# A change to a kernel

A Trainium2 kernel in raw Bass. Each change is traced through the code before it is run; then its result is given, and at the end why.

## The inputs

From the reference program:

~~~python
D_MODEL = 1024
BATCH = 1
SEQ = 1024
DEPTH = 1
CHUNK = 64
D_MIX = D_MODEL
POOL_WIDTH = D_MIX // 2
POOL_WINDOWS = (2, 4, 8, 16)
POOL_GROUPS = len(POOL_WINDOWS)
POOL_CH = POOL_WIDTH // POOL_GROUPS
HEAD_DIM = 64
N_Q_HEADS = (D_MIX - POOL_WIDTH) // HEAD_DIM
N_KV_HEADS = 2
Q_PER_KV = N_Q_HEADS // N_KV_HEADS
WINDOW = 128
N_WIN_CHUNKS = WINDOW // CHUNK
D_FF = 4 * D_MODEL
Q_WIDTH = N_Q_HEADS * HEAD_DIM
KV_WIDTH = N_KV_HEADS * HEAD_DIM
IN_WIDTH = POOL_WIDTH + Q_WIDTH + 2 * KV_WIDTH
NORM_EPS = 1e-6
MASK_VALUE = -1e30
kernel_name = "hybrid_pool_swa_sink_alibi_trunk"
_drawn_inputs = setup_inputs
def setup_inputs(seed: int = 0) -> dict:
    key = jax.random.key(seed)
    ks = jax.random.split(key, 12)
    f32 = jnp.float32
    x = jax.random.normal(ks[0], (BATCH, SEQ, D_MODEL), f32)
    norm1_g = 1.0 + 0.05 * jax.random.normal(ks[1], (DEPTH, D_MODEL), f32)
    w_in = jax.random.normal(ks[2], (DEPTH, D_MODEL, IN_WIDTH), f32) * D_MODEL ** -0.5
    pool_w = jax.random.normal(ks[3], (DEPTH, POOL_GROUPS, POOL_CH, POOL_CH), f32) * POOL_CH ** -0.5
    pool_scale = 1.0 + 0.1 * jax.random.normal(ks[4], (DEPTH, POOL_WIDTH), f32)
    q_norm_g = 1.0 + 0.05 * jax.random.normal(ks[5], (DEPTH, HEAD_DIM), f32)
    k_norm_g = 1.0 + 0.05 * jax.random.normal(ks[6], (DEPTH, HEAD_DIM), f32)
    sinks = 0.5 * jax.random.normal(ks[7], (DEPTH, N_Q_HEADS), f32)
    w_out = jax.random.normal(ks[8], (DEPTH, D_MIX, D_MODEL), f32) * D_MIX ** -0.5
    norm2_g = 1.0 + 0.05 * jax.random.normal(ks[9], (DEPTH, D_MODEL), f32)
    w_up = jax.random.normal(ks[10], (DEPTH, D_MODEL, D_FF), f32) * D_MODEL ** -0.5
    w_down = jax.random.normal(ks[11], (DEPTH, D_FF, D_MODEL), f32) * D_FF ** -0.5
    return {"x": x, "norm1_g": norm1_g, "w_in": w_in, "pool_w": pool_w,
            "pool_scale": pool_scale, "q_norm_g": q_norm_g, "k_norm_g": k_norm_g,
            "sinks": sinks, "w_out": w_out, "norm2_g": norm2_g,
            "w_up": w_up, "w_down": w_down}
def setup_inputs(seed=0):
    import zlib
    import numpy as np
    out = dict(_drawn_inputs(seed))
    spreads = {}
    factors = {'q_norm_g': 7.525, 'k_norm_g': 7.373, 'sinks': 8.0}
    for name, (base, spread) in spreads.items():
        noise = np.random.default_rng([zlib.crc32(name.encode()), seed]).standard_normal(out[name].shape)
        drawn = base * np.exp(spread * noise) if base else spread * noise
        out[name] = __import__('jax').numpy.asarray(drawn.astype(out[name].dtype))
    for name, factor in factors.items():
        out[name] = (out[name] * factor).astype(out[name].dtype)
    return out
~~~

## The kernel

This version passes the check below. Parts that the changes do not touch are left out, as marked.

~~~python
import concourse.bass as bass
from concourse import mybir
from contextlib import ExitStack
F32 = mybir.dt.float32
F32R = mybir.dt.float32r
BF16 = mybir.dt.bfloat16
ALU = mybir.AluOpType
ACT = mybir.ActivationFunctionType
AX = mybir.AxisListType
P = 128
BANK = 512
HI, LO = 0, 1
def hybrid_trunk(nc, x, x_T, columns, w_in, pool_w, w_out, norm2_g, w_up, w_down, out):
    SEQ, D = x.shape[1], x.shape[2]
    IN_W = w_in.shape[2]
    GROUPS = pool_w.shape[1]
    POOL_W = GROUPS * P
    HD = 64
    NQ = (IN_W - POOL_W - 2 * P) // HD
    D_FF = w_up.shape[2]
    CHUNK = HD
    Q_W = NQ * HD
    KT = D // P
    NT = SEQ // P
    NCH = 2 * NT
    PAIRS = NQ // 2
    WINDOWS = [2 << g for g in range(GROUPS)]
    HALO = WINDOWS[-1]
    EPS = 1e-6
    MASK = -1e30
    NF = D_FF // P
    NCK = NF // 2
    HALF = SEQ // 2
    KH = KT // 2
    ORDER = [h * KH + m for m in range(KH) for h in range(2)]
    assert KT == 8 and NT == 8 and PAIRS == 4 and IN_W == POOL_W + Q_W + 2 * P and D == 2 * BANK
    x_t = x[0].rearrange("(t p) d -> t p d", p=P)
    out_t = out[0].rearrange("(t p) d -> t p d", p=P)
# ... lines 39 to 42 left out
    x1_keep = nc.dram_tensor("x1_keep", [NT, P, D], F32, kind="Internal").ap()
    h_keep = nc.dram_tensor("h_keep", [7, NCK, P, HALF], F32, kind="Internal").ap()
    with ExitStack() as ctx:
        def sem(name):
            return ctx.enter_context(nc.semaphore(name))
        base = nc.sbuf_base + -nc.sbuf_base % 64
        def place(name, kb, shape, dtype):
            t = nc.alloc_sbuf_tensor_at(name, shape, dtype, offset=base + kb * 1024)
            return t[tuple(slice(None) for _ in shape)]
        X_AT = {(0, 1): 0, (0, 0): 16, (1, 0): 32, (1, 1): 48}
        xs = {q: place(f"xs{q[0]}{q[1]}", kb, [P, 2, KH, HALF], F32R) for q, kb in X_AT.items()}
        def act(part, kh, t, parts=slice(0, P)):
            return xs[kh, t // KH][parts, part, :, (t % KH) * P:(t % KH + 1) * P]
        def act_f(part, kh, t, parts=slice(0, P)):
            return act(part, kh, t, parts).bitcast(F32)
        WGT = 2 * KT * IN_W
# ... lines 59 to 61 left out
        FREE = 16320
        mem = place("mem", 144, [P, FREE], F32)
        at = [0]
        def take(words):
            a = at[0]
            at[0] += words
            assert at[0] <= FREE
            return a
        def view(a, words):
            return mem[:, a:a + words]
        KV_W = 2 * P
        UB = HALO + P
# ... lines 74 to 103 left out
        W_OUT_SLOT = [0, 1, 2, 3, 4, 0, 1, 4]
        dist = view(a_ws, P)
        resid = ([view(a_x + i * D, D) for i in range(2)] + [view(a_A + i * D, D) for i in range(2)]
                 + [view(a_B + i * D, D) for i in range(4)])
# ... lines 108 to 110 left out
        cols = small(KT + GROUPS + 2 + PAIRS)
# ... lines 112 to 115 left out
        NH = NQ + 2
# ... lines 117 to 135 left out
        s_op = [place(f"s_op{i}", kb, [P, 2, 2, HALF], F32R) for i, kb in enumerate((16, 0, 136))]
        b_op = [place(f"b_op{i}", kb, [P, 2, 2, BANK], F32R) for i, kb in enumerate((24, 8, 128))]
        b_sum = [place(f"b_sum{i}", kb, [P, 2, BANK], F32) for i, kb in enumerate((184, 188))]
        bank = [ctx.enter_context(nc.psum_tensor(f"bank{i}", [P, BANK], F32)) for i in range(8)]
        KV_B, Q_B, U_B = 2, 3, 4
        XT_B = [[5, 6], [1, 7]]
        UT_B, QT_B, KT_B = 0, 1, 7
        MIX_B, SC_B, OUT_B = 0, [5, 6], 7
        TOK_B = [2, 3, 4, 0]
# ... lines 145 to 150 left out
        stored = sem("stored")
# ... lines 152 to 172 left out
        mix_done, mix_hi, mix_lo = sem("mix_done"), sem("mix_hi"), sem("mix_lo")
        scores_done, biased, max_ready, negmax_ready, gap_ready = (sem(n) for n in (
            "scores_done", "biased", "max_ready", "negmax_ready", "gap_ready"))
        exp_done, denom_ready, inv_ready, probs_ready = (sem(n) for n in (
            "exp_done", "denom_ready", "inv_ready", "probs_ready"))
        pT_done, pT_copied, pv_done, att_hi, att_lo = (sem(n) for n in (
            "pT_done", "pT_copied", "pv_done", "att_hi", "att_lo"))
        tok_done, tok_added = sem("tok_done"), sem("tok_added")
        w_hi, w_lo = sem("w_hi"), sem("w_lo")
        w_diff_ready, w_one_ready, w_two_ready, w_four_ready = (sem(n) for n in (
            "w_diff_ready", "w_one_ready", "w_two_ready", "w_four_ready"))
        b12_kept, t_step, t_hi, t_lo = sem("b12_kept"), sem("t_step"), sem("t_hi"), sem("t_lo")
        up_done, act_read, dve_read = sem("up_done"), sem("act_read"), sem("dve_read")
        relu_done, h_ready, h_sum = sem("relu_done"), sem("h_ready"), sem("h_sum")
        op_hi, op_lo, b_summed = sem("op_hi"), sem("op_lo"), sem("b_summed")
        dn_group, dn_done, dn_evac = sem("dn_group"), sem("dn_done"), sem("dn_evac")
        KV_COLS, Q_COLS, U_COLS = slice(POOL_W + Q_W, IN_W), slice(POOL_W, POOL_W + Q_W), slice(0, POOL_W)
        PIECES = {0: (KV_COLS, Q_COLS, U_COLS), 1: (slice(POOL_W, IN_W), U_COLS)}
        def w_pieces(k):
            return PIECES.get(k, (slice(0, IN_W),))
        def w_count(k, cols=U_COLS):
            done = sum(len(w_pieces(j)) for j in range(k))
            return done + 1 + min(i for i, c in enumerate(w_pieces(k)) if c.start <= cols.start and cols.stop <= c.stop)
        NTOK = 2 * NT
        FIRST_XT = [(0, 0), (0, 1), (1, 0), (1, 1)]
        UP = ("M1", "M7", "M6", "M4", "M5", "M2", "M3")
        X_OP = {"M1": xs[0, 0], "M2": xs[1, 0], "M3": xs[1, 1], "M7": xs[0, 1], **t_op}
        SEQ = ([(c, m) for c in range(2) for m in ("M1", "M2")] + [(c, "M7") for c in range(2)]
               + [(0, "M6"), (0, "M4"), (0, "M5"), (1, "M6"), (0, "M3"), (1, "M4"), (1, "M5"), (2, "M1"), (1, "M3")]
               + [(c, m) for c in range(2, NCK) for m in UP if (c, m) != (2, "M1")])
        N_UP = len(SEQ)
        PQR = ((3, 5, 2), (0, 6, 4))
        A22, E, A11, C, DD, SA, SB, A12, A21 = range(9)
        def h_row(c, h):
            return h_set[c % 2][:, h, :] if h < 7 else h_mid[:, h - 7, :]
        def done_at(c, m):
            return SEQ.index((c, m)) + 1
        def act_at(c, m):
            return sum(1 for d in SEQ[:done_at(c, m)] if d[1] in ("M1", "M7", "M6", "M3"))
        def xt_bank(T, i):
            return bank[XT_B[T % 2][i]]
        def xT_count(T, i):
            return FIRST_XT.index((T, i)) + 1 if T < 2 else 2 * T + i + 1
        def weight_block(n):
            c, m = SEQ[n]
            r = raw[c % 2]
            return {"M1": r[:, 0:KH, 0:P], "M6": r[:, 0:KH, 0:P], "M2": r[:, KH:KT, 0:P], "M3": r[:, KH:KT, 0:P],
                    "M5": r[:, 0:KH, P:2 * P], "M4": r[:, KH:KT, P:2 * P], "M7": w_diff[c % 2]}[m]
        DOWN = ((SA, "B11", None, None, ((1, 0, ALU.add), (1, 1, ALU.subtract))),
                (SB, "B11", "B12", ALU.add, ((1, 1, ALU.add),)),
                (A11, "B12", "B22", ALU.subtract, ((0, 1, ALU.add), (1, 1, ALU.add))),
                (C, "B22", None, None, ((0, 0, ALU.subtract), (0, 1, ALU.add))),
                (DD, "B11", "B22", ALU.add, ((0, 0, ALU.add), (1, 1, ALU.add))),
                (A22, "B21", "B11", ALU.subtract, ((0, 0, ALU.add), (1, 0, ALU.add))),
                (E, "B21", "B22", ALU.add, ((0, 0, ALU.add),)))
        SUMMED = [p for p in range(7) if DOWN[p][2]]
        NG = NCK // 2
        DOWN_BANK = ((3, 5, 2, 1), (0, 6, 4, 7))
        def group_rows(q, g):
            return d_raw[q][:, 2 * g:2 * g + 2, :]
        def tile(t):
            return slice(t * P, (t + 1) * P)
        block = ctx.enter_context(nc.Block())
        @block.sync
        def _(sp):
            def load_xT(t):
                if t >= 2:
                    sp.wait_ge(xT_lo, xT_count(t - 2, 1))
                sp.dma_start(xT_slot[t % 2], x_T[t]).then_inc(xT_in[t % 2], 16)
            def load_x(t):
                if t >= 1:
                    sp.wait_ge(sumsq_ready, t)
                sp.dma_start(x_tok, x_t[t]).then_inc(x_tok_in, 16)
            def load_w_in(k):
                if k >= 6:
                    sp.wait_ge(w_in_lo, w_count(k - 6))
                sp.dma_start(w_in_stage[k % 6], w_in_k[k]).then_inc(w_in_in[k % 6], 16)
            def load_w_out(k):
                slot = W_OUT_SLOT[k]
                if slot in W_OUT_SLOT[:k]:
                    sp.wait_ge(rows_lo, W_OUT_SLOT.index(slot) + 1)
                dst, done = w_out_stage[slot], w_out_in[slot]
                if k < KT // 2:
                    sp.dma_start(dst, w_out_k[k]).then_inc(done, 16)
                else:
                    for s in range(2):
                        r = POOL_W + (s * PAIRS + k - KT // 2) * HD
                        sp.dma_start(dst[s * HD:(s + 1) * HD, :], w_out[0, r:r + HD, :]).then_inc(done, 16)
            def load_raw(c):
                sp.dma_start(raw[c % 2], w_up_k[:, :, c * 2 * P:(c + 1) * 2 * P]).then_inc(raw_in[c % 2], 16)
            def keep_x1(t):
                sp.wait_ge(tok_added, 2 * t + 2)
                sp.dma_start(x1_keep[ORDER[t]], resid[t]).then_inc(x1_kept[t // 2], 16)
            def keep_h(c):
                sp.wait_ge(h_sum, 5 * c + 3)
                sp.dma_start(h_keep[0:5, c].rearrange("i p n -> p i n"), h_set[c % 2][:, 0:5, :]).then_inc(h_first_kept[c % 2], 16)
                sp.wait_ge(h_sum, 5 * c + 5)
                sp.dma_start(h_keep[5:7, c].rearrange("i p n -> p i n"), h_set[c % 2][:, 5:7, :]).then_inc(h_rest_kept[c % 2], 16)
# ... lines 271 to 284 left out
            def load_d(q, g):
                i, k = int(q[1]) - 1, int(q[2]) - 1
                js = slice(2 * g, 2 * g + 2)
                sp.dma_start(d_raw[q][:, js, :], w_down_i[i][:, js, k * BANK:(k + 1) * BANK]).then_inc(d_in[q][g], 16)
            def bring_x1(t):
                sp.dma_start(resid[t], x1_keep[t]).then_inc(x1_back[t // KH], 16)
            def store_out(i, k):
                for st in range(KH):
                    t = KH * i + st
                    sp.dma_start(out_t[t][:, k * BANK:(k + 1) * BANK],
                                 resid[t][:, k * BANK:(k + 1) * BANK]).then_inc(stored, 16)
            load_xT(0)
            for k in range(6):
# ... lines 298 to 321 left out
            for t in range(2):
                sp.dma_start(resid[t], x_t[ORDER[t]]).then_inc(resid_in[t], 16)
            sp.wait_ge(uT_done, NT)
            sp.wait_ge(kT_done, NT)
            sp.wait_ge(values_ready, NT)
            for t in range(2, 4):
                sp.dma_start(resid[t], x_t[ORDER[t]]).then_inc(resid_in[t], 16)
            sp.wait_ge(mix_done, NT)
            sp.wait_ge(scores_done, 2 * NT)
            sp.wait_ge(biased, 2 * NT)
            sp.dma_start(norm2_row, norm2_g.to_broadcast([P, D])).then_inc(norm2_in, 16)
            for t in range(4, NT):
                sp.dma_start(resid[t], x_t[ORDER[t]]).then_inc(resid_in[t], 16)
            sp.wait_ge(pv_done, NT)
            load_raw(0)
# ... lines 337 to 358 left out
            for G in range(5, 7 * NG):
# ... lines 360 to 365 left out
                if G == 5:
                    for i in range(2):
                        sp.wait_ge(h_rest_kept[i], 16 * NCK // 2)
                        sp.wait_ge(h_first_kept[i], 16 * NCK // 2)
                    for m in range(KH):
                        sp.wait_ge(x1_kept[m], 32)
                if 5 <= G < 9:
                    bring_x1(KH + G - 5)
                if 10 <= G < 18:
                    load_d("B22", G - 10)
                if 15 <= G < 19:
                    bring_x1(G - 15)
                if 26 <= G < 34:
                    sp.wait_ge(b_summed, 2 * NG)
                    load_d("B21", G - 26)
                if G == 4 * NG + 6:
                    sp.wait_ge(dn_evac, 4 * 4)
                    store_out(0, 1)
                if G == 5 * NG + 6:
                    sp.wait_ge(dn_evac, 5 * 4)
                    store_out(1, 1)
                if G == 6 * NG + 6:
                    sp.wait_ge(dn_evac, 6 * 4)
                    store_out(1, 0)
            for st in range(KH):
                sp.wait_ge(dn_evac, 6 * 4 + st + 1)
                sp.dma_start(out_t[st][:, 0:BANK], resid[st][:, 0:BANK]).then_inc(stored, 16)
            sp.wait_ge(stored, 16 * NTOK)
        @block.gpsimd
        def _(pool):
            nc.gpsimd.memset(ident, 0.0).then_inc(setup_pool, 1)
            nc.gpsimd.memset(minus_half, -0.5).then_inc(setup_pool, 1)
            pool.wait_ge(setup_pool, 2)
            nc.gpsimd.affine_select(out=ident, in_=ident, compare_op=ALU.not_equal, fill=1.0, base=0,
                                    pattern=[[-1, P]], channel_multiplier=1).then_inc(setup_pool, 1)
            for s in range(2):
                pool.wait_ge(setup_pool, 3 + s)
                nc.gpsimd.iota(dist[s * HD:(s + 1) * HD, :], [[-1, P]], base=CHUNK, channel_multiplier=1,
                               allow_small_or_imprecise_dtypes=True).then_inc(setup_pool, 1)
            pool.wait_ge(setup_pool, 5)
            nc.gpsimd.iota(edge, [[0, GROUPS], [1, HALO]], base=1, channel_multiplier=0,
                           allow_small_or_imprecise_dtypes=True).then_inc(setup_pool, 1)
            pool.wait_ge(setup_pool, 6)
            def inverse_rms(T):
                pool.wait_ge(sumsq_ready, T + 1)
                nc.gpsimd.tensor_scalar(out=var[:, T:T + 1], in0=ssq[:, T:T + 1], scalar1=1.0 / D, scalar2=EPS,
                                        op0=ALU.mult, op1=ALU.add).then_inc(var_ready, 1)
                pool.wait_ge(var_ready, T + 1)
                nc.gpsimd.tensor_tensor(out=rinv[:, T:T + 1], in0=var[:, T:T + 1], in1=minus_half[:, 0:1],
                                        op=ALU.pow).then_inc(rinv_ready, 1)
            def window_sums(t):
# ... lines 417 to 423 left out
                for n, (dst, d0, src, s0, g0, shift) in enumerate(sums):
# ... lines 425 to 427 left out
                    nc.gpsimd.tensor_tensor(out=dst[:, d0:d0 + cnt, lo:UB], in0=src[:, s0:s0 + cnt, lo:UB],
                                            in1=src[:, s0:s0 + cnt, lo - shift:UB - shift],
                                            op=ALU.add).then_inc(win_step, 1)
            def head_squares(t):
                pool.wait_ge(q_copied, t + 1)
                pool.wait_ge(kv_copied, t + 1)
                qk = qkv[:, 0:Q_W + P]
                nc.gpsimd.tensor_tensor(out=squares, in0=qk, in1=qk, op=ALU.mult).then_inc(squares_ready, 1)
            def head_inverse_rms(t):
                pool.wait_ge(h_ssq_ready, t + 1)
                nc.gpsimd.tensor_scalar(out=h_var, in0=h_ssq, scalar1=1.0 / HD, scalar2=EPS,
                                        op0=ALU.mult, op1=ALU.add).then_inc(h_var_ready, 1)
                pool.wait_ge(h_var_ready, t + 1)
                nc.gpsimd.tensor_tensor(out=h_rinv, in0=h_var, in1=minus_half, op=ALU.pow).then_inc(h_rinv_ready, 1)
            def weight_sums(c, first=True, last=True):
                r = raw[c % 2]
                w11, w12, w21, w22 = (r[:, k:k + KH, f:f + P] for f in (0, P) for k in (0, KH))
                if first:
# ... lines 446 to 449 left out
                    pool.wait_ge(w_diff_ready, c + 1)
                    nc.gpsimd.tensor_tensor(out=w21, in0=w21, in1=w22, op=ALU.add).then_inc(w_one_ready, 1)
                if last:
                    pool.wait_ge(w_one_ready, c + 1)
# ... lines 454 to 479 left out
            def down_sum(G):
                p, g = divmod(G, NG)
                _, qa, qb, op, _ = DOWN[p]
                pool.wait_ge(d_in[qa][g], 16)
                pool.wait_ge(d_in[qb][g], 16)
                if G == SUMMED[0] * NG:
                    for i in range(2):
                        pool.wait_ge(h_first_kept[i], 16 * NCK // 2)
                pool.wait_ge(op_lo, 2 * (G - 1))
                nc.gpsimd.tensor_tensor(out=b_sum[G % 2], in0=group_rows(qa, g), in1=group_rows(qb, g),
                                        op=op).then_inc(b_summed, 1)
# ... lines 491 to 496 left out
        def _(sc):
            def sum_squares(T, src):
                if T >= 1:
                    sc.wait_ge(sumsq_ready, T)
                nc.scalar.activation(junk, src, ACT.Square, accum_out=ssq[:, T:T + 1]).then_inc(sumsq_ready, 1)
            def sum_squares_x(t):
                sc.wait_ge(x_tok_in, 16 * (t + 1))
                sum_squares(t, x_tok)
            def sum_squares_x1(t):
                sc.wait_ge(tok_added, 2 * t + 2)
                sum_squares(NT + t, resid[t])
            def x_high(t, halves=range(2)):
                for i in halves:
                    sc.wait_ge(xT_in[t % 2], 16 * (t // 2 + 1))
                    nc.scalar.activation(act(HI, i, t), xT_slot[t % 2][:, KH * i:KH * i + KH, :], ACT.Copy).then_inc(xT_hi, 1)
            def xT_high(T):
                t = ORDER[T - NT]
# ... lines 514 to 528 left out
            def split_w_in(k, pieces):
                for i in pieces:
                    cols = w_pieces(k)[i]
                    sc.wait_ge(w_in_in[k % 6], 16 * (k // 6 + 1))
                    nc.scalar.activation(w_in_s[:, k, HI, cols], w_in_stage[k % 6][:, cols], ACT.Copy,
                                         scale=g1[:, k:k + 1]).then_inc(w_in_hi, 1)
            def split_w_out(k):
                sc.wait_ge(in_done, KT * (NT - 1) + (2 * D * (k + 1) - 1) // (2 * IN_W) + 1)
                sc.wait_ge(w_out_in[W_OUT_SLOT[k]], w_out_count(k))
                nc.scalar.activation(w_out_s[:, k, HI, :], w_out_stage[W_OUT_SLOT[k]], ACT.Copy).then_inc(rows_hi, 1)
            def w_out_count(k):
                return sum(16 if j < KT // 2 else 32 for j in range(k + 1) if W_OUT_SLOT[j] == W_OUT_SLOT[k])
            def copy_kv(t):
                if t >= 1:
                    sc.wait_ge(values_ready, t)
                    sc.wait_ge(uT_done, t)
                    sc.wait_ge(kT_done, t)
                sc.wait_ge(kv_done, t + 1)
                sc.wait_ge(rinv_ready, t + 1)
                nc.scalar.activation(qkv[:, Q_W:Q_W + KV_W], bank[KV_B][:, 0:KV_W], ACT.Copy,
                                     scale=rinv[:, t:t + 1]).then_inc(kv_copied, 1)
            def copy_q(t):
                sc.wait_ge(q_done, t + 1)
                nc.scalar.activation(qkv[:, 0:Q_W].rearrange("p (t s d) -> p s t d", s=2, t=PAIRS),
                                     bank[Q_B][:, :].rearrange("p (s t d) -> p s t d", s=2, t=PAIRS),
                                     ACT.Copy, scale=rinv[:, t:t + 1]).then_inc(q_copied, 1)
            def copy_u(t):
                sc.wait_ge(in_done, KT * (t + 1))
                nc.scalar.activation(u_tok, bank[U_B][:, :], ACT.Copy, scale=rinv[:, t:t + 1]).then_inc(u_copied, 1)
            def evac_u(t):
                if t == 0:
                    sc.wait_ge(pads_ready, 2)
                sc.wait_ge(uT_done, t + 1)
                if t >= 1:
                    sc.wait_ge(pooled_ready, t)
                    sc.wait_ge(u_T_ready, t)
                    nc.scalar.activation(u_T[:, :, 0:HALO], u_T[:, :, P:P + HALO], ACT.Copy).then_inc(halo_ready, 1)
                    sc.wait_ge(halo_ready, t)
                nc.scalar.activation(u_T[:, :, HALO:UB], bank[UT_B][:, :].rearrange("p (g n) -> p g n", g=GROUPS),
                                     ACT.Copy).then_inc(u_T_ready, 1)
            def evac_qk(t):
                if t == 0:
                    sc.wait_ge(setup_done, 4)
                sc.wait_ge(qT_done, t + 1)
                nc.scalar.activation(q_T, bank[QT_B][:, :].rearrange("p (t c i) -> p c t i", t=PAIRS, c=2), ACT.Copy,
                                     scale=q_gain).then_inc(q_T_ready, 1)
                sc.wait_ge(kT_done, t + 1)
                nc.scalar.activation(keys_T[:, CHUNK + t * P:CHUNK + (t + 1) * P], bank[KT_B][:, 0:P], ACT.Copy,
                                     scale=k_gain).then_inc(keys_ready, 1)
            def evac_probs(t):
                for s in range(2):
                    sc.wait_ge(pT_done, 2 * t + s + 1)
                    if t >= 1:
                        sc.wait_ge(pv_done, t)
                    nc.scalar.activation(probs_T[s], bank[SC_B[s]][:, :], ACT.Copy).then_inc(pT_copied, 1)
            def mix_high(t):
                sc.wait_ge(mix_done, t + 1)
                for g in range(GROUPS):
                    nc.scalar.activation(act(HI, 0, t)[:, g, :], bank[MIX_B][:, g * P:(g + 1) * P], ACT.Copy,
                                         scale=pool_sc[:, g:g + 1]).then_inc(mix_hi, 1)
            def attention_high(t):
                sc.wait_ge(pv_done, t + 1)
                src = bank[OUT_B][:, :].rearrange("p (c t i) -> p t c i", c=2, t=PAIRS)
                nc.scalar.activation(act(HI, 1, t).rearrange("p t (c i) -> p t c i", c=2), src, ACT.Copy).then_inc(att_hi, 1)
            def exponentials(t, kv_heads=(0, 1)):
                for s in kv_heads:
                    n = 2 * t + s
                    sc.wait_ge(negmax_ready, n + 1)
                    for b in range(4):
                        nc.scalar.activation(scores[s][:, b, :], scores[s][:, b, :], ACT.Exp,
                                             bias=neg_max[s][:, b:b + 1],
                                             accum_out=row_sum[s][:, b:b + 1]).then_inc(exp_done, 1)
                    sc.wait_ge(gap_ready, n + 1)
                    nc.scalar.activation(sink_exp[s], sink_gap[s], ACT.Exp).then_inc(exp_done, 1)
# ... lines 603 to 615 left out
            def split_t(m):
                sc.wait_ge(t_step, 4 * KH)
                src = t_pair[:, :, ("M5", "M6", "M4").index(m)].rearrange("p m k n -> p k m n")
                nc.scalar.activation(t_op[m][:, HI].rearrange("p k (m n) -> p k m n", n=P), src, ACT.Copy).then_inc(t_hi, 1)
            def square(c, h):
                nc.scalar.activation(h_row(c, h), h_row(c, h), ACT.Square).then_inc(h_ready, 1)
            def keep_part(c, m):
                src, dst, freed = {"M1": (PQR[c % 2][0], u_one, 3), "M7": (PQR[c % 2][1], u_seven, 2),
                                   "M6": (PQR[c % 2][0], u_two, 1)}[m]
                sc.wait_ge(up_done, done_at(c, m))
                if c >= 2:
                    sc.wait_ge(dve_read, 3 * (c - 2) + freed)
                if m == "M1" and c == 0:
                    sc.wait_ge(rows_lo, KT)
                if m == "M6" and c == 0:
                    sc.wait_ge(xT_done, 2 * NT)
                nc.scalar.activation(dst[c % 2], bank[src][:, :], ACT.Copy).then_inc(act_read, 1)
            def added_z(c, i):
                h = (A12, A22, A11)[i]
                sc.wait_ge(dve_read, 3 * c + i + 1)
                nc.scalar.activation(h_row(c, h), h_row(c, h), ACT.Relu).then_inc(relu_done, 1)
                sc.wait_ge(relu_done, 3 * c + i + 1)
                square(c, h)
            def chained_z(c):
                sc.wait_ge(up_done, done_at(c, "M3"))
                sc.wait_ge(h_sum, 5 * c)
                nc.scalar.activation(h_row(c, A21), bank[PQR[c % 2][0]][:, :], ACT.Relu).then_inc(act_read, 1)
                sc.wait_ge(act_read, act_at(c, "M3"))
                square(c, A21)
            def split_operands(G):
                p, g = divmod(G, NG)
                if G < 3:
                    sc.wait_ge(up_done, done_at(NCK - 1, ("M1", "M7", "M5")[G]))
                    if G == 2:
                        sc.wait_ge(w_lo, N_UP)
                elif (G - 2) % NG == 0:
                    sc.wait_ge(dn_done, 4 * ((G - 2) // NG))
                else:
                    sc.wait_ge(dn_group, (G - 3) // NG * (NG - 1) + (G - 3) % NG + 1)
                sc.wait_ge(s_in_landed[G % 3], 16 * (G // 3 + 1))
                nc.scalar.activation(s_op[G % 3][:, HI], s_in[G % 3], ACT.Copy).then_inc(op_hi, 1)
                if p in SUMMED:
                    sc.wait_ge(b_summed, SUMMED.index(p) * NG + g + 1)
                    src = b_sum[G % 2]
                else:
                    sc.wait_ge(d_in[DOWN[p][1]][g], 16)
                    src = group_rows(DOWN[p][1], g)
                nc.scalar.activation(b_op[G % 3][:, HI], src, ACT.Copy).then_inc(op_hi, 1)
            sc.dma_start(cols, columns).then_inc(cols_in, 16)
            x_high(0, (0,))
            sc.wait_ge(cols_in, 16)
# ... lines 667 to 724 left out
            for n in range(N_UP):
# ... lines 726 to 733 left out
                    keep_part(c, m)
                elif m == "M4":
                    added_z(c, 0)
                elif m == "M5":
                    added_z(c, 1)
                    if c < 2:
                        added_z(c, 2)
                elif m == "M2" and c >= 2:
                    added_z(c, 2)
                elif m == "M3":
                    chained_z(c)
                if c == NCK - 1 and m in ("M5", "M2"):
                    split_operands(("M5", "M2").index(m))
            for G in range(2, 7 * NG):
                split_operands(G)
        @block.vector
        def _(dve):
            def x_low(t, halves=range(2)):
                for i in halves:
                    dve.wait_ge(xT_hi, xT_count(t, i))
                    nc.vector.tensor_tensor(out=act(LO, i, t), in0=xT_slot[t % 2][:, KH * i:KH * i + KH, :],
                                            in1=act_f(HI, i, t), op=ALU.subtract).then_inc(xT_lo, 1)
            def xT_low(T):
                t = ORDER[T - NT]
                paired = T % 2 == 1
                for i in ((1,) if paired else range(2)):
                    dve.wait_ge(xT_hi, 2 * T + (1 if paired else i + 1))
                    src = xt_bank(T, i)[:, :].rearrange("p (k n) -> p k n", k=4)
                    nc.vector.tensor_tensor(out=act(LO, i, t), in0=src, in1=act_f(HI, i, t),
                                            op=ALU.subtract).then_inc(xT_lo, 1)
                if paired:
                    dve.wait_ge(xT_hi, 2 * T + 2)
                    nc.vector.tensor_tensor(out=act(LO, 0, t), in0=t_pair[:, (T - NT) // 2, 3], in1=act_f(HI, 0, t),
                                            op=ALU.subtract).then_inc(xT_lo, 1)
            def x_combine(m):
                T = NT + 2 * m + 1
# ... lines 770 to 778 left out
                nc.vector.tensor_tensor(out=t1, in0=t1, in1=b11, op=ALU.subtract).then_inc(t_step, 1)
                nc.vector.tensor_tensor(out=t2, in0=b11, in1=t3, op=ALU.add).then_inc(t_step, 1)
                dve.wait_ge(t_step, 4 * m + 3)
                nc.vector.tensor_tensor(out=t4, in0=b21, in1=t2, op=ALU.subtract).then_inc(t_step, 1)
            def normed_x1(t):
                T = NT + t
                dve.wait_ge(rinv_ready, T + 1)
                dve.wait_ge(xT_done, 2 * t)
                dve.wait_ge(tok_added, 2 * t + 2)
                if t == 0:
                    dve.wait_ge(norm2_in, 16)
                nc.vector.scalar_tensor_tensor(out=x_norm, in0=resid[t], scalar=rinv[:, T:T + 1], in1=norm2_row,
                                               op0=ALU.mult, op1=ALU.mult).then_inc(x_norm_ready, 1)
            def split_w_in(k, pieces):
                for i in pieces:
                    cols = w_pieces(k)[i]
                    dve.wait_ge(w_in_hi, w_count(k, cols))
                    nc.vector.scalar_tensor_tensor(out=w_in_s[:, k, LO, cols], in0=w_in_stage[k % 6][:, cols],
                                                   scalar=g1[:, k:k + 1], in1=w_in_s[:, k, HI, cols].bitcast(F32),
                                                   op0=ALU.mult, op1=ALU.subtract).then_inc(w_in_lo, 1)
            def split_w_out(k):
                dve.wait_ge(rows_hi, k + 1)
                nc.vector.tensor_tensor(out=w_out_s[:, k, LO, :], in0=w_out_stage[W_OUT_SLOT[k]],
                                        in1=w_out_s[:, k, HI, :].bitcast(F32), op=ALU.subtract).then_inc(rows_lo, 1)
# ... lines 803 to 815 left out
            def place_values(t):
                dve.wait_ge(kv_copied, t + 1)
                v = qkv[:, Q_W + P:Q_W + KV_W]
                nc.vector.tensor_copy(values[:, t % 4, 1, :], v)
                nc.vector.tensor_copy(values[HD:P, t % 4, 0, :], v[0:HD, :])
                nc.vector.tensor_copy(values[0:HD, (t + 1) % 4, 0, :], v[HD:P, :]).then_inc(values_ready, 1)
            def head_sums(t):
                dve.wait_ge(squares_ready, t + 1)
                nc.vector.reduce_sum(h_ssq, squares.rearrange("p (h d) -> p h d", d=HD), axis=AX.X).then_inc(h_ssq_ready, 1)
            def head_norm(t):
                dve.wait_ge(h_rinv_ready, t + 1)
                qk = qkv[:, 0:Q_W + P].rearrange("p (h d) -> p h d", d=HD)
                scale = h_rinv.rearrange("p (h a) -> p h a", a=1).to_broadcast([P, NH, HD])
                nc.vector.tensor_tensor(out=qk, in0=qk, in1=scale, op=ALU.mult).then_inc(qk_ready, 1)
            def softmax_head(t, kv_heads=(0, 1)):
                for s in kv_heads:
# ... lines 832 to 836 left out
                    if t == 0:
                        nc.vector.tensor_tensor(out=dst[:, 0, :, CHUNK:], in0=src[:, 0, :, CHUNK:], in1=slopes[:, :, CHUNK:],
                                                op=ALU.add)
                        nc.vector.tensor_tensor(out=dst[:, 1, :, :], in0=src[:, 1, :, :], in1=slopes,
                                                op=ALU.add).then_inc(biased, 1)
                    else:
                        both = slopes.rearrange("p (c t) j -> p c t j", c=1).to_broadcast([P, 2, 2, P])
                        nc.vector.tensor_tensor(out=dst, in0=src, in1=both, op=ALU.add).then_inc(biased, 1)
                    dve.wait_ge(biased, n + 1)
                    nc.vector.reduce_max(smax[s], scores[s], axis=AX.X).then_inc(max_ready, 1)
# ... lines 847 to 852 left out
            def softmax_tail(t):
                for s in range(2):
                    n = 2 * t + s
                    dve.wait_ge(exp_done, 5 * (n + 1))
                    nc.vector.tensor_tensor(out=denom[s], in0=row_sum[s], in1=sink_exp[s],
                                            op=ALU.add).then_inc(denom_ready, 1)
                    dve.wait_ge(denom_ready, n + 1)
                    nc.vector.reciprocal(inv_den[s], denom[s]).then_inc(inv_ready, 1)
# ... lines 861 to 865 left out
            def mix_low(t):
                dve.wait_ge(mix_hi, GROUPS * (t + 1))
                for g in range(GROUPS):
                    nc.vector.scalar_tensor_tensor(out=act(LO, 0, t)[:, g, :], in0=bank[MIX_B][:, g * P:(g + 1) * P],
                                                   scalar=pool_sc[:, g:g + 1], in1=act_f(HI, 0, t)[:, g, :],
                                                   op0=ALU.mult, op1=ALU.subtract).then_inc(mix_lo, 1)
            def attention_low(t):
                dve.wait_ge(att_hi, t + 1)
                src = bank[OUT_B][:, :].rearrange("p (c t i) -> p t c i", c=2, t=PAIRS)
                hi, lo = (part.rearrange("p t (c i) -> p t c i", c=2) for part in (act_f(HI, 1, t), act(LO, 1, t)))
                nc.vector.tensor_tensor(out=lo, in0=src, in1=hi, op=ALU.subtract).then_inc(att_lo, 1)
            def add_out(G, bank_of_out, t, dh):
                dve.wait_ge(tok_done, G + 1)
                dst = resid[t][:, dh * BANK:(dh + 1) * BANK]
                nc.vector.tensor_tensor(out=dst, in0=bank_of_out[:, :], in1=dst, op=ALU.add).then_inc(tok_added, 1)
            def add_x1(t):
                dve.wait_ge(resid_in[t], 16)
                for dh in range(2):
                    add_out(2 * t + dh, bank[TOK_B[(2 * t + dh) % 4]], t, dh)
            def w_low(n):
                dve.wait_ge(w_hi, n + 1)
                nc.vector.tensor_tensor(out=ring[n % 6][:, LO], in0=weight_block(n), in1=ring[n % 6][:, HI].bitcast(F32),
                                        op=ALU.subtract).then_inc(w_lo, 1)
            def t_low(m):
                dve.wait_ge(t_hi, ("M6", "M4", "M5").index(m) + 1)
                src = t_pair[:, :, ("M5", "M6", "M4").index(m)].rearrange("p m k n -> p k m n")
                hi, lo = (t_op[m][:, part].rearrange("p k (m n) -> p k m n", n=P) for part in (HI, LO))
                nc.vector.tensor_tensor(out=lo, in0=src, in1=hi.bitcast(F32), op=ALU.subtract).then_inc(t_lo, 1)
            def add_z(c, i):
# ... lines 895 to 904 left out
                nc.vector.tensor_tensor(out=h_row(c, h), in0=bank[src][:, :], in1=kept[c % 2],
                                        op=ALU.add).then_inc(dve_read, 1)
            def h_add(c, out, a, b, op, squares_at):
                dve.wait_ge(h_ready, 4 * c + squares_at)
                if out in (E, C, DD):
                    if c >= 2:
                        dve.wait_ge(h_first_kept[c % 2], 16 * (c // 2))
                elif c >= 2:
                    dve.wait_ge(h_rest_kept[c % 2], 16 * (c // 2))
                nc.vector.tensor_tensor(out=h_row(c, out), in0=h_row(c, a), in1=h_row(c, b),
                                        op=op).then_inc(h_sum, 1)
            def operands_low(G):
                p, g = divmod(G, NG)
                dve.wait_ge(op_hi, 2 * G + 1)
                nc.vector.tensor_tensor(out=s_op[G % 3][:, LO], in0=s_in[G % 3], in1=s_op[G % 3][:, HI].bitcast(F32),
                                        op=ALU.subtract).then_inc(op_lo, 1)
                src = b_sum[G % 2] if p in SUMMED else group_rows(DOWN[p][1], g)
                dve.wait_ge(op_hi, 2 * G + 2)
                nc.vector.tensor_tensor(out=b_op[G % 3][:, LO], in0=src, in1=b_op[G % 3][:, HI].bitcast(F32),
                                        op=ALU.subtract).then_inc(op_lo, 1)
            def add_product(p, st):
                dve.wait_ge(dn_done, 4 * p + st + 1)
                outs = DOWN[p][4]
                for n, (i, k, op) in enumerate(outs):
                    dst = resid[KH * i + st][:, k * BANK:(k + 1) * BANK]
                    ins = nc.vector.tensor_tensor(out=dst, in0=dst, in1=bank[DOWN_BANK[p % 2][st]][:, :], op=op)
                    if n == len(outs) - 1:
                        ins.then_inc(dn_evac, 1)
            dve.wait_ge(setup_pool, 6)
            steps = [0]
            def step(ins):
                steps[0] += 1
                ins.then_inc(setup_dve, 1)
                dve.wait_ge(setup_dve, steps[0])
# ... lines 939 to 945 left out
            def window_edges():
                for g, w in enumerate(WINDOWS):
                    step(nc.vector.tensor_scalar(out=edge[:, g, :], in0=edge[:, g, :], scalar1=float(w), scalar2=None,
                                                 op0=ALU.min))
                step(nc.vector.reciprocal(edge, edge))
                for g, w in enumerate(WINDOWS):
                    step(nc.vector.tensor_scalar(out=edge[:, g, :], in0=edge[:, g, :], scalar1=float(w), scalar2=None,
                                                 op0=ALU.mult))
# ... lines 954 to 1033 left out
            for n in range(N_UP):
# ... lines 1035 to 1049 left out
                elif m == "M5":
                    add_z(c, 1)
                    if c < 2:
                        add_z(c, 2)
                elif m == "M2" and c >= 2:
                    add_z(c, 2)
                if m in ("M4", "M5", "M2") and n + 5 < N_UP:
                    w_low(n + 5)
                ended = 0 if (c, m) == (1, "M6") else 1 if (c, m) == (2, "M1") else c if m == "M3" and c >= 2 else None
                if ended is not None:
                    h_add(ended, E, A12, A22, ALU.subtract, 2)
                    h_add(ended, C, A11, A12, ALU.add, 3)
                    h_add(ended, DD, A11, A22, ALU.add, 3)
                if (c, m) == (0, "M3"):
                    h_add(c, SA, A21, A22, ALU.add, 4)
                    h_add(c, SB, A21, A11, ALU.subtract, 4)
                if c == NCK - 1 and m in ("M5", "M2"):
                    operands_low(("M5", "M2").index(m))
            h_add(NCK - 1, SA, A21, A22, ALU.add, 4)
            h_add(NCK - 1, SB, A21, A11, ALU.subtract, 4)
            for G in range(2, 7 * NG):
                operands_low(G)
                p, g = divmod(G - 2, NG)
                if p >= 1 and g < 4:
                    if p in (1, 3) and g == 0:
                        dve.wait_ge(x1_back[1 if p == 1 else 0], 16 * KH)
                    add_product(p - 1, g)
            for st in range(4):
                add_product(6, st)
        @block.tensor
        def _(pe):
            def passes(out_ap, lhs, rhs, first, last, chained=False):
                nc.tensor.matmul(out_ap, lhs[HI], rhs[HI], start=first, stop=False, skip_group_check=chained)
                nc.tensor.matmul(out_ap, lhs[HI], rhs[LO], start=False, stop=False, skip_group_check=chained)
                return nc.tensor.matmul(out_ap, lhs[LO], rhs[HI], start=False, stop=last, skip_group_check=chained)
            def transpose_x(T):
                pe.wait_ge(x_norm_ready, T - NT + 1)
                pe.wait_ge(xT_lo, 2 * T)
                if T == NT + 1:
                    pe.wait_ge(att_lo, NT)
                if T >= NT + 2:
                    pe.wait_ge(t_step, 4 * ((T - NT) // 2))
                for i in range(2):
                    for k in range(4):
                        last = nc.tensor.transpose(xt_bank(T, i)[:, k * P:(k + 1) * P],
                                                   x_norm[:, (4 * i + k) * P:(4 * i + k + 1) * P], ident)
                    last.then_inc(xT_done, 1)
            def project_in(t, ks):
                lhs = lambda k: [act(part, k // KH, t)[:, k % KH, :] for part in (HI, LO)]
                rhs = lambda k, a, n: [w_in_s[:, k, part, a:a + n] for part in (HI, LO)]
                for k in ks:
                    if k in (0, KT // 2):
                        pe.wait_ge(xT_lo, xT_count(t, k // KH))
                    if t == 0:
                        pe.wait_ge(w_in_lo, w_count(k, KV_COLS))
                    first, stop = k == 0, k == KT - 1
                    if k == 0 and t >= 1:
                        pe.wait_ge(kv_copied, t)
                    last = passes(bank[KV_B][:, 0:KV_W], lhs(k), rhs(k, POOL_W + Q_W, KV_W), first, stop)
# ... lines 1109 to 1161 left out
            def transpose_probs(t):
                for c in range(2):
                    pe.wait_ge(probs_ready, PAIRS * (2 * t + c + 1))
                    for pr in range(PAIRS):
                        last = nc.tensor.transpose(bank[SC_B[c]][:, pr * P:(pr + 1) * P], scores[c][:, pr, :], ident)
                    last.then_inc(pT_done, 1)
            def mix(t):
                pe.wait_ge(pooled_ready, t + 1)
                pe.wait_ge(u_T_ready, t + 1)
                if t == 0:
                    pe.wait_ge(pool_map_in, 16)
                windows = [win_a[:, 0, :], win_b[:, 0, :], win_a[:, 2, :], win_b[:, 2, :]]
                for g in range(GROUPS):
                    last = nc.tensor.matmul(bank[MIX_B][:, g * P:(g + 1) * P], pool_map[:, g, :],
                                            windows[g][:, HALO:UB], start=True, stop=True)
                last.then_inc(mix_done, 1)
# ... lines 1178 to 1193 left out
            def attend(t):
                pe.wait_ge(values_ready, t + 1)
                if t + 1 < NT:
                    pe.wait_ge(keys_ready, t + 2)
                pe.wait_ge(pT_copied, 2 * t + 2)
                for c in range(2):
                    cols = slice(c * 2 * P, (c + 1) * 2 * P)
                    for s in range(2):
                        half = slice(s * HD, (s + 1) * HD)
                        last = nc.tensor.matmul(bank[OUT_B][half, cols], values[:, t % 4, c, half], probs_T[s][:, cols],
                                                start=True, stop=True)
                last.then_inc(pv_done, 1)
# ... lines 1206 to 1242 left out
            def up(n):
# ... lines 1244 to 1247 left out
                if c < 2:
# ... lines 1249 to 1252 left out
                    elif m == "M7":
                        pe.wait_ge(t_step, 4 * KH)
                if c == 0:
                    pe.wait_ge(xT_lo, 4 * NT - 2 if m in ("M1", "M2") else 4 * NT)
                    if m in t_op:
                        pe.wait_ge(t_lo, ("M6", "M4", "M5").index(m) + 1)
                if m == "M1" and c >= 2:
                    pe.wait_ge(act_read, act_at(c - 2, "M3"))
                elif m == "M7" and c >= 2:
                    pe.wait_ge(dve_read, 3 * (c - 2) + 1)
                elif m == "M2" and c >= 2:
                    pe.wait_ge(dve_read, 3 * (c - 2) + 3)
                elif m == "M3":
                    pe.wait_ge(dve_read, 3 * c + 2)
                elif m in ("M6", "M4", "M5"):
                    pe.wait_ge(act_read, act_at(c, {"M6": "M1", "M4": "M7", "M5": "M6"}[m]))
                pe.wait_ge(w_lo, n + 1)
                for k in range(KH):
                    last = passes(out[:, :], [ring[n % 6][:, part, k, :] for part in (HI, LO)],
                                  [X_OP[m][:, part, k, :] for part in (HI, LO)],
                                  first and k == 0, k == KH - 1, chained=not first)
                last.then_inc(up_done, 1)
            def down(p, g):
                G = p * NG + g
                pe.wait_ge(op_lo, 2 * G + 2)
                tiles = [(j, st) for j in range(2) for st in range(4)]
                if p == 6 and g == NG - 1:
                    tiles = [(j, st) for st in range(4) for j in range(2)]
                for j, st in tiles:
                    if g == 0 and j == 0 and p >= 2:
                        pe.wait_ge(dn_evac, 4 * (p - 2) + st + 1)
                    if G in (0, NG) and j == 0 and st == 0:
                        pe.wait_ge(dve_read, 3 * (NCK if G else NCK - 1))
                        pe.wait_ge(act_read, 4 * (NCK if G else NCK - 1))
                    last = passes(bank[DOWN_BANK[p % 2][st]][:, :],
                                  [s_op[G % 3][:, part, j, st * P:(st + 1) * P] for part in (HI, LO)],
                                  [b_op[G % 3][:, part, j, :] for part in (HI, LO)],
                                  g == 0 and j == 0, g == NG - 1 and j == 1)
                    if g == NG - 1 and j == 1:
                        last.then_inc(dn_done, 1)
                if g < NG - 1:
                    last.then_inc(dn_group, 1)
            for n in range(N_UP):
                up(n)
                if n == 1:
                    transpose_x(2 * NT - 1)
            for p in range(7):
                for g in range(NG):
                    down(p, g)
_INS = ["x", "x_T", "columns", "w_in", "pool_w", "w_out", "norm2_g", "w_up", "w_down"]
def kernel(**inputs):
    import numpy as np
    import concourse.bacc as bacc
    from concourse.bass_utils import run_bass_kernel_spmd
    nc = bacc.Bacc("TRN2", target_bir_lowering=False, num_devices=1)
    x = np.asarray(inputs["x"])
    twice = lambda a: np.tile(np.asarray(a)[0], 2)[:, None]
# ... lines 1310 to 1313 left out
    laid["columns"] = np.concatenate(
        [np.asarray(inputs["norm1_g"]).reshape(-1, P).T, np.asarray(inputs["pool_scale"]).reshape(-1, P).T,
         twice(inputs["q_norm_g"]), twice(inputs["k_norm_g"]),
         np.concatenate([np.tile(sinks[i::2], (P // 2, 1)) for i in range(2)])], axis=1)
    arrays, args = {}, []
    for name in _INS:
        a = np.ascontiguousarray(laid[name])
        arrays[f"in_{name}"] = a
        args.append(nc.dram_tensor(f"in_{name}", a.shape, mybir.dt.from_np(a.dtype), kind="ExternalInput").ap())
    shape = arrays["in_x"].shape
    args.append(nc.dram_tensor("out_x", shape, F32, kind="ExternalOutput").ap())
# ... lines 1325 to 1328 left out
~~~

## The check

Each version is built for the chip and then run in the instruction-level simulator with its race detector on. The run must end, and the outputs must be finite and agree with the reference within bounds. A version can fail by a data race, a semaphore race, a deadlock, NaN or inf, wrong values, a read of memory that it has not written, or a refusal by the build. The simulator fills memory that was never written with NaN and refuses most reads of bytes that still belong to an earlier tile.

## Change 1, to the kernel above

~~~diff
--- before.py
+++ after.py
@@ -227,6 +227,7 @@
                 (E, "B21", "B22", ALU.add, ((0, 0, ALU.add),)))
         SUMMED = [p for p in range(7) if DOWN[p][2]]
         NG = NCK // 2
+        LAST_CUT = BANK // 2
         DOWN_BANK = ((3, 5, 2, 1), (0, 6, 4, 7))
         def group_rows(q, g):
             return d_raw[q][:, 2 * g:2 * g + 2, :]
@@ -389,8 +390,9 @@
                     store_out(1, 0)
             for st in range(KH):
                 sp.wait_ge(dn_evac, 6 * 4 + st + 1)
-                sp.dma_start(out_t[st][:, 0:BANK], resid[st][:, 0:BANK]).then_inc(stored, 16)
-            sp.wait_ge(stored, 16 * NTOK)
+                cols = slice(0, LAST_CUT if st == KH - 1 else BANK)
+                sp.dma_start(out_t[st][:, cols], resid[st][:, cols]).then_inc(stored, 16)
+            sp.wait_ge(stored, 16 * (NTOK + 1))
         @block.gpsimd
         def _(pool):
             nc.gpsimd.memset(ident, 0.0).then_inc(setup_pool, 1)
@@ -746,6 +748,8 @@
                     split_operands(("M5", "M2").index(m))
             for G in range(2, 7 * NG):
                 split_operands(G)
+            sc.wait_ge(dn_evac, 7 * 4 + 1)
+            sc.dma_start(out_t[KH - 1][:, LAST_CUT:BANK], resid[KH - 1][:, LAST_CUT:BANK]).then_inc(stored, 16)
         @block.vector
         def _(dve):
             def x_low(t, halves=range(2)):
@@ -1074,8 +1078,12 @@
                     if p in (1, 3) and g == 0:
                         dve.wait_ge(x1_back[1 if p == 1 else 0], 16 * KH)
                     add_product(p - 1, g)
-            for st in range(4):
+            for st in range(3):
                 add_product(6, st)
+            for i, cols in enumerate((slice(0, LAST_CUT), slice(LAST_CUT, BANK))):
+                dve.wait_ge(dn_done, 6 * 4 + 4 + i)
+                nc.vector.tensor_tensor(out=resid[3][:, cols], in0=resid[3][:, cols],
+                                        in1=bank[DOWN_BANK[0][3]][:, cols], op=ALU.add).then_inc(dn_evac, 1)
         @block.tensor
         def _(pe):
             def passes(out_ap, lhs, rhs, first, last, chained=False):
@@ -1277,7 +1285,7 @@
                 pe.wait_ge(op_lo, 2 * G + 2)
                 tiles = [(j, st) for j in range(2) for st in range(4)]
                 if p == 6 and g == NG - 1:
-                    tiles = [(j, st) for st in range(4) for j in range(2)]
+                    tiles = [(j, st) for st in range(3) for j in range(2)]
                 for j, st in tiles:
                     if g == 0 and j == 0 and p >= 2:
                         pe.wait_ge(dn_evac, 4 * (p - 2) + st + 1)
@@ -1287,8 +1295,17 @@
                     last = passes(bank[DOWN_BANK[p % 2][st]][:, :],
                                   [s_op[G % 3][:, part, j, st * P:(st + 1) * P] for part in (HI, LO)],
                                   [b_op[G % 3][:, part, j, :] for part in (HI, LO)],
-                                  g == 0 and j == 0, g == NG - 1 and j == 1)
+                                  g == 0 and j == 0,
+                                  j == 1 and (g == NG - 1 or p == 6 and g == NG - 2 and st == 3))
                     if g == NG - 1 and j == 1:
+                        last.then_inc(dn_done, 1)
+                if p == 6 and g == NG - 1:
+                    for cols in (slice(0, LAST_CUT), slice(LAST_CUT, BANK)):
+                        for j in range(2):
+                            last = passes(bank[DOWN_BANK[0][3]][:, cols],
+                                          [s_op[G % 3][:, part, j, 3 * P:4 * P] for part in (HI, LO)],
+                                          [b_op[G % 3][:, part, j, cols] for part in (HI, LO)],
+                                          False, j == 1, chained=True)
                         last.then_inc(dn_done, 1)
                 if g < NG - 1:
                     last.then_inc(dn_group, 1)
~~~

### Trace

1. Hunks in order.
- Constants: `LAST_CUT = BANK // 2` = 256.
- SP: the last four stores narrow the st = 3 one to columns 0:256. The final wait becomes `16 * (NTOK + 1)`. Touches `resid[0..3]`, `out_t`, `stored`, `dn_evac`.
- Scalar queue: after all `split_operands`, a wait on `dn_evac` 29 and a DMA of `resid[3][:, 256:512]` that increments `stored`.
- Vector: `add_product(6, st)` for st 0..2 only, then two half-width adds from `bank[DOWN_BANK[0][3]]`, with waits on `dn_done` 28 and 29, each incrementing `dn_evac`.
- Tensor, `tiles` in the last group: st 0..2 only.
- Tensor, stop flag: also set for p = 6, g = NG - 2, st = 3, j = 1. After the tiles of the last group, a two-half loop into the same bank with `chained=True` and a `dn_done` increment per half.

2. Constants. D_FF = 4096, so NF = 32, NCK = 16, NG = 8. Product 6 covers G = 48..55; its last group is G = 55, slot 55 % 3 = 1. `DOWN_BANK[0]` = (3, 5, 2, 1) and 6 % 2 = 0, so st = 3 is bank 1 in both the old expression and the new one. The output list of DOWN[6] is `((0, 0, ALU.add),)`, so st = 3 lands in `resid[3][:, 0:512]` by addition. The new adds have the same destination and op, cut at 256.

3. Do the `dn_done` counts agree? Products 0..5 give 24. In G = 55, st 0, 1, 2 with j = 1 give 25, 26, 27. The loop over `cols` increments after its inner j loop, giving 28 and 29. Vector waits in `add_product(6, 0..2)` are 25, 26, 27, then `6 * 4 + 4 + i` gives 28, 29. All from one engine in order. G = 54 does not increment `dn_done`, since its test still reads `g == NG - 1`. Counts agree.

4. Does the accumulation survive? At G = 48, j = 0, `first` is true for bank 1, st = 3: one start clears the bits and writes all 512 columns. G = 48..54 accumulate. At G = 54, j = 1, st = 3, stop is now true; the Trainium skill's PSUM page says the last flag has no effect on the bits. At G = 55 the halves run with start False, so each adds where its bits are set, and no second start clears the other half. Each half gets j = 0 and 1, three passes each: the same contributions as before. The last matmul of each half has stop True. `skip_group_check` is passed as `chained`, the form `up` uses for a continued bank. Values are right if nothing disturbs them.

5. Operands. Stationary `s_op[1][:, part, j, 384:512]` is [128, 128]; moving `b_op[1][:, part, j, cols]` is [128, 256]; output is [128, 256] inside one bank. The wait `op_lo` at 2 * 55 + 2 = 112 stands at the top of `down` and covers both. No slot is refilled after G = 55, so the longer reading of slot 1 meets no writer. Legal and ordered.

6. Stores. `dn_evac`: 24 after products 0..5, then 25, 26, 27 from st 0..2, then 28, 29. SP's st = 3 wait is 24 + 3 + 1 = 28, after which columns 0:256 are final. The scalar queue waits for `7 * 4 + 1` = 29, after which 256:512 are final. PE's own waits on `dn_evac`, at most 4 * 4 + 4 = 20, are untouched. The two DMAs cover disjoint halves of `out_t[3]` and of `resid[3]`, and SP's DMA reading 0:256 while Vector writes 256:512 shares no bytes.

7. `stored`. `store_out` is called three times with KH = 4 DMAs each: 12. The last SP loop adds 4 and the scalar queue 1: 17 = NTOK + 1 with NTOK = 16. The only printed wait on `stored` is for 272, the complete total, so partial increments from two queues cannot satisfy it early. No semaphore fault here.

8. Names. `cols` is now local to the SP and Vector block functions. Apart from the new lines, the printed body of SP does not use it, and that of Vector uses it only inside the nested `split_w_in`, which assigns its own. The outer `cols` buffer is loaded in the scalar function, which does not assign it at its own level. Some Vector lines at 939 to 945 are left out; no use of the outer buffer is visible there. In `down`, `cols` is local. `LAST_CUT` is defined in the enclosing function before the block.

9. Deadlock? PE in G = 55 waits only at its top, for `op_lo`. Vector's `operands_low(55)` comes before the final adds. The scalar wait on 29 and the DMA behind it are the queue's last work, so nothing that brings `dn_evac` to 29 stands behind the wait. SP reaches its total after the scalar DMA. No cycle.

10. Bank 1 during the tail. How are the first half's read and the second half's writes ordered? PE:
`for cols in (slice(0, LAST_CUT), slice(LAST_CUT, BANK)):` ... `last.then_inc(dn_done, 1)`.
After the matmul that brings `dn_done` to 28, PE proceeds to six matmuls into bank 1, columns 256:512, with no wait between. Vector:
`dve.wait_ge(dn_done, 6 * 4 + 4 + i)` with i = 0 is met at 28, and the `tensor_tensor` reads `bank[DOWN_BANK[0][3]][:, cols]`, bank 1, columns 0:256. Both accesses span all 128 partitions, so every quadrant is shared.
Bytes are disjoint, so the ordinary overlap question closes. The bank question does not: the Trainium skill's PSUM page says that TensorE writing and VectorE reading one bank × quadrant at once raises a collision even at disjoint columns, and that guards must be by bank, not by address.

11. Could some other wait separate them? Vector may be busy with `add_product(6, 2)` when 28 arrives, having waited for 27, when PE began the first half. That add covers 512 PSUM fp32 columns, and the fp32 formula of the Vector page, (512 + 151) / 0.96, is about 690 ns. PE's first half is six matmuls of 256 columns, about 109 ns each when warm if they stream at one column per cycle, so about 655 ns. Vector is thus free about when 28 arrives, and the second half occupies a similar stretch. The half add takes about 420 ns, inside that stretch. Even with other timing, no semaphore orders them: PE does not wait for `dn_evac` 28, and Vector's wait for 29 comes after its first read.

12. Does the old order have this exposure? Before the change, st = 3 was complete over all of bank 1 before 28, and PE's last write preceded Vector's read. For st 0..2, Vector reads banks 3, 5, 2 while PE moves to the next bank. Those neighbours remain clean, as st = 2 in bank 2 and the half loop in bank 1 differ. The second add waits for 29, after PE's last write, and is clean. Only the i = 0 add is exposed.

13. Weighing. Accumulation, counts, stores, names and termination close. The remaining fault is the unordered pair in bank 1: Vector's read of columns 0:256 against PE's writes to 256:512, on all quadrants. No wait separates it and the timing estimate places the accesses together. The forecast is a PSUM bank conflict reported as a data race; the residual chance of a pass is that the detector judges by bytes alone.

Verdict before the run: it fails with a data race (chance of passing: 12 in 100).

### Result

The version failed with a data race.

~~~text
PsumBankConflict: PSUM bank conflict (core 0): DVE READ(bank1) and the earlier PE WRITE(bank1) both use PSUM bank 1, partitions 0-31, and nothing orders them: the earlier instruction is PE instruction #4006 and engine DVE is only synchronized with PE instructions through #4000.
Prior Instruction I-8779 :  PE Matmult out=[dt.float32@bank1_set+256:[[512, 128], [1, 256]]] in=[dt.float32r@b_op1_88_set+768:[[2048, 128], [1, 256]], dt.float32r@s_op1_85_set+1920:[[2048, 128], [1, 128]]] start_tensor_calc=False stop_tensor_calc=True tile_size=(128, 128) tile_position=(0, 0)  update:S[dn_done]++1
Current Instruction I-4230 : DVE TensorTensor wait:S[dn_done]>=28 out=[dt.float32@mem_54_set+3072:[[16320, 128], [1, 256]]] in=[dt.float32@mem_54_set+3072:[[16320, 128], [1, 256]], dt.float32@bank1_set:[[512, 128], [1, 256]]] op=AluOpType.add  update:S[dn_evac]++1
~~~

## Trying a fix

Step 10 found it: PE #4006, last of six writes at `bank1_set+256`, follows #4000, which `dn_done` 28 covers. A repair must move those writes off bank 1; bank 7 is free after `dn_evac` 24, and a wait on `dn_evac` 28 would lose the overlap.

~~~diff
--- before.py
+++ after.py
@@ -1081,8 +1081,9 @@
             for st in range(3):
                 add_product(6, st)
-            for i, cols in enumerate((slice(0, LAST_CUT), slice(LAST_CUT, BANK))):
+            for i, cols in enumerate((slice(0, BANK), slice(LAST_CUT, BANK))):
                 dve.wait_ge(dn_done, 6 * 4 + 4 + i)
+                dve.wait_ge(dn_evac, 6 * 4 + 3 + i)
                 nc.vector.tensor_tensor(out=resid[3][:, cols], in0=resid[3][:, cols],
-                                        in1=bank[DOWN_BANK[0][3]][:, cols], op=ALU.add).then_inc(dn_evac, 1)
+                                        in1=bank[DOWN_BANK[i][3]][:, cols], op=ALU.add).then_inc(dn_evac, 1)
         @block.tensor
         def _(pe):
@@ -1301,10 +1302,11 @@
                         last.then_inc(dn_done, 1)
                 if p == 6 and g == NG - 1:
-                    for cols in (slice(0, LAST_CUT), slice(LAST_CUT, BANK)):
+                    pe.wait_ge(dn_evac, 6 * 4)
+                    for i, cols in enumerate((slice(0, LAST_CUT), slice(LAST_CUT, BANK))):
                         for j in range(2):
-                            last = passes(bank[DOWN_BANK[0][3]][:, cols],
+                            last = passes(bank[DOWN_BANK[i][3]][:, cols],
                                           [s_op[G % 3][:, part, j, 3 * P:4 * P] for part in (HI, LO)],
                                           [b_op[G % 3][:, part, j, cols] for part in (HI, LO)],
-                                          False, j == 1, chained=True)
+                                          i == 1 and j == 0, j == 1, chained=i == 0)
                         last.then_inc(dn_done, 1)
                 if g < NG - 1:
~~~

While Vector reads all of bank 1, PE writes only bank 7. Bank 1's right half holds groups 48 to 54; bank 7 starts afresh and holds group 55, so two adds give the whole sum. The wait for 24 frees bank 7; the wait for `dn_evac` 28 orders the second add's reread. Totals stay 29 and 17. The remaining risk is a group check on the reopened half bank, or a fault hidden so far in the stores. Chance of passing: 90 in 100.

The patched version passed the check.

The pass confirms that moving the second half to bank 7 clears the conflict and that the values and totals agree; it was not run on a chip. The patch cures the fault and keeps the overlap. It gives up the half-width first add, so SP's store of columns 0:256 waits for a full-width one. The wait for `dn_evac` 27 orders more than bank 7 needs. The wait for `dn_evac` 24 is also covered by queue order: Vector issues the add that brings the count to 24 before `operands_low(54)`, and PE has already waited for `op_lo` 112. No run tested the patch without these waits. Moving the writes was not the only possible repair: by the code, a PE wait for `dn_evac` 28 before the second half would also order the pair, without the overlap.

## Why change 1 failed

The deciding rule is in the message and in the Trainium skill's PSUM page: a TensorE write and a VectorE read of one bank × quadrant must be ordered, whatever the columns. Before change 1, all of bank 1's writes came before the last `dn_done` increment. If the two overlapped on a chip, the run would end with error 1004 and the read could return wrong data (not run).

The trace in hindsight. The verdict was right. Step 10 decided it, on "with no wait between"; step 12 rightly confined it to the i = 0 add. Step 11's times, about 655, 690 and 420 ns, recompute as given but are estimates from page formulas; the missing semaphore, not the times, carries the case. Step 8 rested partly on left-out Vector lines. Step 13's doubt, a detector that "judges by bytes alone", is settled: it judges by bank. The failing run did not test the values and stores of steps 4, 6 and 7. The patched version passed with the stores and totals of steps 6 and 7 unchanged, but it sums the second half in two banks, so step 4's single accumulation there stays untested.

To carry over. When two of TensorE, VectorE and ScalarE access PSUM with nothing to order them, as when a tile's final accumulation is split, check the bank and quadrant of both accesses, reads included; disjoint columns of one bank and quadrant give no protection.
